# Two-layer trunk of windowed attention and gated state-space mixing with layer norm

A Trainium2 kernel in Tile, and a series of changes to it. Each change is traced through the code, then its result is given.

The kernel runs two layers over 2,048 tokens in four chunks of 512, keeping the layer's activations in `h_dram` between the layers. Each chunk stages its input as high and low F32R parts, projects it on the Tensor engine with three matmuls per product, and then runs windowed attention and a state-space scan for each half. Results leave PSUM through the Scalar and Vector engines, and the output projections accumulate into the `racc` tiles, which are layer-normed and stored by DMA. Weights are loaded through the three-slot tags `wr`, `wh` and `wl`, while `kcar`, `halo` and `state` carry values from chunk to chunk. The framework derives every semaphore from the recorded tile accesses, and the pool slots bound how far one step may run ahead of another.

## The inputs

The reference program's inputs, by name, type and shape:

~~~text
x: float32 [1, 2048, 1024]
w_in: float32 [2, 1024, 5136]
conv_w: float32 [2, 4, 1536]
conv_b: float32 [2, 1536]
dt_bias: float32 [2, 16]
a_log: float32 [2, 16]
d_skip: float32 [2, 16]
ssm_norm_w: float32 [2, 1024]
sinks: float32 [2, 16]
w_out: float32 [2, 2048, 1024]
ln_g: float32 [2, 1024]
ln_b: float32 [2, 1024]
~~~

## The kernel

This version passes the check below.

~~~python
from contextlib import ExitStack
import numpy as np
import concourse.bass as bass
import concourse.tile as tile
from concourse import mybir
from concourse.masks import make_identity
from concourse._compat import with_exitstack
F32 = mybir.dt.float32
F32R = mybir.dt.float32r
BF16 = mybir.dt.bfloat16
U8 = mybir.dt.uint8
AF = mybir.ActivationFunctionType
ALU = mybir.AluOpType
AX = mybir.AxisListType
P = 128
D = 1024
SEQ = 2048
DEPTH = 2
CH = 512
NCH = SEQ // CH
NB = CH // P
KT = D // P
ALPHA = (2.0 * DEPTH) ** 0.25
EPS = 1e-5
NEG = -1.0e30
WP = 512
GB = 1
@with_exitstack
def trunk(ctx, tc, a):
    nc = tc.nc
    PS = bass.MemoryType.PSUM
    const = ctx.enter_context(tc.tile_pool(name="const", bufs=1))
    lay = ctx.enter_context(tc.tile_pool(name="lay", bufs=2))
    xp = ctx.enter_context(tc.tile_pool(name="xp", bufs=1))
    wp = ctx.enter_context(tc.tile_pool(name="wp", bufs=3))
    ap_ = ctx.enter_context(tc.tile_pool(name="attn", bufs=2))
    sp = ctx.enter_context(tc.tile_pool(name="ssm", bufs=1))
    tp = ctx.enter_context(tc.tile_pool(name="tmp", bufs=2))
    sm = ctx.enter_context(tc.tile_pool(name="small", bufs=2))
    dram = ctx.enter_context(tc.tile_pool(name="dram", bufs=1, space=bass.MemoryType.DRAM))
    ps_acc = ctx.enter_context(tc.tile_pool(name="ps_acc", bufs=4, space=PS))
    ps_cm = ctx.enter_context(tc.tile_pool(name="ps_cm", bufs=2, space=PS))
    ps_mx = ctx.enter_context(tc.tile_pool(name="ps_mx", bufs=2, space=PS))
    def bank(pool, name):
        return pool.tile([P, 512], F32, name=name, tag="bank")
    h_dram = [dram.tile([CH, D], F32, name=f"h{c}") for c in range(NCH)]
    def w_load(src, n):
        t = wp.tile([P, WP], F32, name="wr")
        t = t[:, 0:n]
        nc.sync.dma_start(out=t if len(src.shape) == 2 else t.rearrange("p (k n) -> p k n", k=src.shape[1]), in_=src)
        return t
    ident = const.tile([P, P], F32, name="ident")
    make_identity(nc, ident)
    triu = const.tile([P, P], F32, name="triu")
    nc.sync.dma_start(out=triu, in_=a["triu"])
    triq = const.tile([P, P], F32, name="triq")
    nc.vector.tensor_scalar(out=triq, in0=triu, scalar1=0.25, scalar2=None, op0=ALU.mult)
    ones = const.tile([P, P], F32, name="ones")
    nc.vector.memset(ones, 1.0)
    low = const.tile([P, P], U8, name="low")
    nc.vector.tensor_copy(out=low, in_=w_load(a["low"], P))
    dh = const.tile([P, 16], F32, name="dh")
    nc.sync.dma_start(out=dh, in_=a["dh"])
    selc = const.tile([P, NB, P], F32R, name="selc")
    selc_f = w_load(a["selc"], 512)
    nc.vector.tensor_copy(out=selc, in_=selc_f.rearrange("p (c l) -> p c l", c=NB))
    zero = wp.tile([P, WP], F32, name="wr")[:, 0:192]
    nc.vector.memset(zero, 0.0)
    mhalf = const.tile([P, NB], F32, name="mhalf")
    nc.vector.memset(mhalf, -0.5)
    vw = []
    for i in range(3):
        pair = []
        for s in "hl":
            t = const.tile([P, 192], F32R, name=f"vw{s}{i}")
            nc.vector.tensor_copy(out=t, in_=zero)
            pair.append(t)
        vw.append(pair)
    kcar = [const.tile([P, 2, P], F32R, name=f"kc{i}") for i in range(4)]
    state = [const.tile([P, 512], F32, name=f"st{i}") for i in range(2)]
    halo = const.tile([P, 12, 3], F32, name="halo")
    cnt = {"w": 0, "vw": 0}
    def split(dst_h, dst_l, src, eng):
        if eng == "act":
            nc.scalar.copy(out=dst_h, in_=src)
        elif eng == "pool":
            nc.gpsimd.tensor_copy(out=dst_h, in_=src)
        else:
            nc.vector.tensor_copy(out=dst_h, in_=src)
        nc.vector.tensor_tensor(out=dst_l, in0=src, in1=dst_h.bitcast(F32), op=ALU.subtract)
    def w_split(dsrc, n, scale=None):
        src = w_load(dsrc, n)
        h = wp.tile([P, WP], F32R, name="wh")
        l = wp.tile([P, WP], F32R, name="wl")
        hs, ls = h[:, 0:n], l[:, 0:n]
        if scale is None:
            cnt["w"] += 1
            split(hs, ls, src, "act" if cnt["w"] % 4 == 0 else "pool")
        else:
            nc.scalar.activation(out=hs, in_=src, func=AF.Copy, scale=scale)
            nc.vector.scalar_tensor_tensor(out=ls, in0=src, scalar=scale, in1=hs.bitcast(F32),
                                           op0=ALU.mult, op1=ALU.subtract)
        return hs, ls
    def layer_consts(L):
        c = {}
        t = lay.tile([P, 64], F32, name="rows")
        nc.sync.dma_start(out=t, in_=a["rows"][L])
        c["dtb"] = t[:, 0:16]
        c["aexp"] = lay.tile([P, 16], F32, name="aexp")
        nc.scalar.activation(out=c["aexp"], in_=t[:, 16:32], func=AF.Exp)
        c["dsk"] = lay.tile([P, 16], F32, name="dsk")
        nc.vector.tensor_scalar(out=c["dsk"], in0=t[:, 32:48], scalar1=0.5, scalar2=None, op0=ALU.mult)
        c["nsink"] = lay.tile([P, 16], F32, name="nsink")
        nc.vector.tensor_scalar(out=c["nsink"], in0=t[:, 48:64], scalar1=-1.0, scalar2=None, op0=ALU.mult)
        c["conv"] = lay.tile([P, 12, 5], F32, name="conv")
        nc.sync.dma_start(out=c["conv"], in_=a["conv"][L])
        c["nw"] = lay.tile([P, 8], F32, name="nw")
        nc.sync.dma_start(out=c["nw"], in_=a["nw"][L])
        return c
    def x_tiles():
        xh = [xp.tile([P, 4, CH], F32R, name=f"xh{i}") for i in range(2)]
        xl = [xp.tile([P, 4, CH], F32R, name=f"xl{i}") for i in range(2)]
        return xh, xl
    def stage_x(L, c):
        xh, xl = x_tiles()
        if L == 0:
            for k in range(KT):
                src = w_load(a["xT"][c][:, k, :], CH)
                split(xh[k // 4][:, k % 4, :], xl[k // 4][:, k % 4, :], src, "act")
        else:
            for b in range(NB):
                for kk in range(2):
                    r = w_load(h_dram[c][b * P:(b + 1) * P, kk * 512:(kk + 1) * 512], 512)
                    ps = bank(ps_mx, "ps_xt")
                    for k in range(4):
                        o = k * P
                        nc.tensor.transpose(out=ps[:, k * P:(k + 1) * P], in_=r[:, o:o + P], identity=ident)
                    pv = ps.rearrange("p (k t) -> p k t", k=4)
                    split(xh[kk][:, :, b * P:(b + 1) * P], xl[kk][:, :, b * P:(b + 1) * P], pv, "act")
        X = [(xh[k // 4][:, k % 4, :], xl[k // 4][:, k % 4, :]) for k in range(KT)]
        racc = []
        for b in range(NB):
            r = xp.tile([P, D], F32, name=f"racc{b}")
            src = a["xtok"][c * CH + b * P:c * CH + (b + 1) * P, :] if L == 0 else h_dram[c][b * P:(b + 1) * P, :]
            nc.sync.dma_start(out=r, in_=src)
            racc.append(r)
        return X, racc
    def proj_cm(X, wsrc, ps):
        for half in range(2):
            wh, wl = w_split(wsrc[:, half * 4:half * 4 + 4, :], 512)
            for kk in range(4):
                k = half * 4 + kk
                xh, xl = X[k]
                s = slice(kk * P, (kk + 1) * P)
                nc.tensor.matmul(out=ps, lhsT=wh[:, s], rhs=xh, start=(k == 0), stop=False)
                nc.tensor.matmul(out=ps, lhsT=wh[:, s], rhs=xl, start=False, stop=False)
                nc.tensor.matmul(out=ps, lhsT=wl[:, s], rhs=xh, start=False, stop=(k == KT - 1))
    def proj_tok(X, banks, k, wh, wl):
        for b in range(NB):
            xh, xl = X[k]
            s = slice(b * P, (b + 1) * P)
            nc.tensor.matmul(out=banks[b], lhsT=xh[:, s], rhs=wh, start=(k == 0), stop=False)
            nc.tensor.matmul(out=banks[b], lhsT=xh[:, s], rhs=wl, start=False, stop=False)
            nc.tensor.matmul(out=banks[b], lhsT=xl[:, s], rhs=wh, start=False, stop=(k == KT - 1))
    def stage_vdt(L, lc, X):
        banks = [bank(ps_acc, "ps_v") for _ in range(NB)]
        for k in range(KT):
            wh, wl = w_split(a["wvdt"][L][:, k, :], 272)
            proj_tok(X, [t[:, 0:272] for t in banks], k, wh, wl)
        vr = []
        dtr = sm.tile([P, NB, 16], F32, name="dtr", bufs=1)
        for b in range(NB):
            nc.vector.tensor_tensor(out=dtr[:, b, :], in0=banks[b][:, 256:272], in1=lc["dtb"], op=ALU.add)
            v = ap_.tile([P, 256], F32, name="vr", bufs=5)
            nc.scalar.copy(out=v, in_=banks[b][:, 0:256])
            vr.append(v)
        x = dtr.rearrange("p b h -> p (b h)")
        def t64(name):
            return sm.tile([P, 64], F32, name=name, bufs=1 if name[:2] in ("sp", "dt") and name not in ("dte", "dth") else 2)
        e, s, s2, q = t64("sp_e"), t64("sp_s"), t64("sp_s2"), t64("sp_q")
        nc.scalar.activation(out=e, in_=x, func=AF.Abs)
        nc.scalar.activation(out=e, in_=e, func=AF.Exp, scale=-1.0)
        nc.vector.tensor_scalar(out=s, in0=e, scalar1=2.0, scalar2=None, op0=ALU.add)
        nc.vector.reciprocal(out=s, in_=s)
        nc.vector.tensor_tensor(out=s, in0=s, in1=e, op=ALU.mult)
        nc.vector.tensor_tensor(out=s2, in0=s, in1=s, op=ALU.mult)
        nc.vector.tensor_scalar(out=q, in0=s2, scalar1=1.0 / 15, scalar2=None, op0=ALU.mult)
        for n in (13, 11, 9, 7, 5, 3):
            nc.vector.scalar_tensor_tensor(out=q, in0=q, scalar=1.0 / n, in1=s2, op0=ALU.add, op1=ALU.mult)
        nc.vector.scalar_tensor_tensor(out=q, in0=q, scalar=1.0, in1=s, op0=ALU.add, op1=ALU.mult)
        nc.vector.tensor_scalar(out=s, in0=x, scalar1=0.0, scalar2=None, op0=ALU.max)
        dt = t64("dt")
        nc.vector.scalar_tensor_tensor(out=dt, in0=q, scalar=2.0, in1=s, op0=ALU.mult, op1=ALU.add)
        da = sm.tile([P, 2, NB, 16], F32, name="da", bufs=1)
        nc.vector.scalar_tensor_tensor(out=da[:, 0], in0=dt.rearrange("p (b h) -> p b h", b=NB), scalar=-1.0,
                                       in1=lc["aexp"].unsqueeze(1).broadcast_to([P, NB, 16]),
                                       op0=ALU.mult, op1=ALU.mult)
        nc.vector.tensor_copy(out=da[:, 1], in_=da[:, 0])
        daf = da.rearrange("p u b h -> p (u b h)")
        ps = bank(ps_mx, "ps_da")
        nc.tensor.matmul(out=ps[:, 0:64], lhsT=triu, rhs=daf[:, 0:64], start=True, stop=True)
        nc.tensor.matmul(out=ps[:, 64:128], lhsT=ones, rhs=daf[:, 0:64], start=True, stop=True)
        nc.tensor.matmul(out=ps[:, 128:256], lhsT=daf, rhs=triu, start=True, stop=True)
        d = {}
        d["nacs"] = t64("nacs")
        nc.vector.tensor_scalar(out=d["nacs"], in0=ps[:, 0:64], scalar1=-1.0, scalar2=None, op0=ALU.mult)
        d["expA"] = t64("expA")
        nc.scalar.activation(out=d["expA"], in_=ps[:, 0:64], func=AF.Exp)
        nc.vector.tensor_scalar(out=d["expA"], in0=d["expA"], scalar1=0.5, scalar2=None, op0=ALU.mult)
        d["cdec"] = t64("cdec")
        nc.scalar.activation(out=d["cdec"], in_=ps[:, 64:128], func=AF.Exp)
        d["dte"] = t64("dte")
        nc.vector.tensor_tensor(out=d["dte"], in0=ps[:, 64:128], in1=d["nacs"], op=ALU.add)
        nc.scalar.activation(out=d["dte"], in_=d["dte"], func=AF.Exp)
        nc.vector.scalar_tensor_tensor(out=d["dte"], in0=d["dte"], scalar=0.25, in1=dt, op0=ALU.mult, op1=ALU.mult)
        d["dth"] = t64("dth")
        nc.vector.tensor_scalar(out=d["dth"], in0=dt, scalar1=0.5, scalar2=None, op0=ALU.mult)
        at = sm.tile([P, P], F32R, name="acsT")
        nc.vector.tensor_copy(out=at, in_=ps[:, 128:256])
        nc.vector.tensor_tensor(out=at[64:128], in0=ps[64:128, 128:256], in1=at.bitcast(F32)[64:128], op=ALU.subtract)
        d["acsT"] = at
        return vr, d
    def stage_k(L, c, pr, X):
        ps = bank(ps_cm, "ps_k")
        proj_cm(X, a["wcm"][L, pr], ps)
        kts = []
        for i in range(2):
            kv = 2 * pr + i
            kt = ap_.tile([P, 2, P + CH], F32R, name="kt", bufs=2)
            kf = kt.bitcast(F32)
            s, o = (slice(0, 64), slice(64, 128)) if i == 0 else (slice(64, 128), slice(0, 64))
            if c > 0:
                nc.gpsimd.tensor_copy(out=kt[:, :, 0:P], in_=kcar[kv].bitcast(F32))
            nc.scalar.copy(out=kt[s, 0, P:], in_=ps[s])
            nc.vector.tensor_tensor(out=kt[s, 1, P:], in0=ps[s], in1=kf[s, 0, P:], op=ALU.subtract)
            nc.scalar.copy(out=kt[o, 0, P:], in_=ps[s])
            nc.vector.tensor_copy(out=kt[o, 1, P:], in_=kf[s, 1, P:])
            nc.gpsimd.tensor_copy(out=kcar[kv], in_=kf[:, :, CH:CH + P])
            kts.append(kt)
        return kts
    def silu2(ps, name, pool, tag, bufs):
        th = tp.tile([P, 512], F32, name="th", bufs=1)
        nc.scalar.activation(out=th, in_=ps, func=AF.Tanh, scale=0.5)
        z = pool.tile([P, 512], F32, name=name, tag=tag, bufs=bufs)
        nc.vector.scalar_tensor_tensor(out=z, in0=th, scalar=1.0, in1=ps, op0=ALU.add, op1=ALU.mult)
        return z
    def proj_a(L, kv, X):
        qs, zs = [], []
        for j in range(2):
            ps = bank(ps_cm, "ps_q")
            proj_cm(X, a["wcm"][L, 2 + kv * 2 + j], ps)
            q = ap_.tile([P, 2, CH], F32R, name="q", bufs=3)
            qf = q.bitcast(F32)
            u, v = slice(0, 64), slice(64, 128)
            nc.scalar.activation(out=q[u, 0], in_=ps[u], func=AF.Copy, scale=0.125)
            nc.scalar.activation(out=q[v, 1], in_=ps[v], func=AF.Copy, scale=0.125)
            nc.vector.scalar_tensor_tensor(out=q[v, 0], in0=ps[u], scalar=0.125, in1=qf[u, 0],
                                           op0=ALU.mult, op1=ALU.subtract)
            nc.vector.scalar_tensor_tensor(out=q[u, 1], in0=ps[v], scalar=0.125, in1=qf[v, 1],
                                           op0=ALU.mult, op1=ALU.subtract)
            qs.append(q)
        for j in range(2):
            ps = bank(ps_cm, "ps_z")
            proj_cm(X, a["wcm"][L, 10 + kv * 2 + j], ps)
            zs.append(silu2(ps, "zsa", ap_, "zsa", 3))
        return qs, zs
    def v_window(v, kv):
        w = vw[cnt["vw"] % 3]
        cnt["vw"] += 1
        s = v[:, kv * 64:(kv + 1) * 64]
        nc.gpsimd.tensor_copy(out=w[0][:, 64:128], in_=s)
        nc.gpsimd.tensor_tensor(out=w[1][:, 64:128], in0=s, in1=w[0].bitcast(F32)[:, 64:128], op=ALU.subtract)
        return w
    def mix_a(L, lc, c, kv, vr, vprev, kt, qs, zs, mixt):
        bias = ap_.tile([P, 4, P], F32, name="bias", bufs=1)
        nc.sync.dma_start(out=bias, in_=a["bias"][kv])
        ns = lc["nsink"][:, kv * 4:kv * 4 + 4]
        wprev = v_window(vprev, kv) if c > 0 else None
        for b in range(NB):
            first = c == 0 and b == 0
            s4 = tp.tile([P, 4, P], F32, name="e4", bufs=3)
            if first:
                nc.gpsimd.memset(s4, NEG)
            blk = slice(b * P, (b + 1) * P)
            for j in range(2):
                ps = bank(ps_mx, "ps_s").rearrange("p (h u k) -> p h u k", h=2, u=2)
                for i in range(2):
                    if first:
                        ko, ks = ps[:, i, 1, :], slice(P, 2 * P)
                    else:
                        ko, ks = ps[:, i].rearrange("p u k -> p (u k)"), slice(b * P, b * P + 2 * P)
                    nc.tensor.matmul(out=ko, lhsT=qs[j][:, i, blk], rhs=kt[:, 0, ks], start=True, stop=False)
                    nc.tensor.matmul(out=ko, lhsT=qs[j][:, i, blk], rhs=kt[:, 1, ks], start=False, stop=True)
                sj = s4[:, 2 * j:2 * j + 2, :]
                if not first:
                    nc.scalar.copy(out=sj, in_=ps[:, :, 0, :])
                nc.vector.copy_predicated(out=sj, mask=low.unsqueeze(1).broadcast_to([P, 2, P]), data=ps[:, :, 1, :])
            m = sm.tile([P, 4], F32, name="m")
            for h in range(4):
                nc.vector.tensor_tensor_reduce(out=s4[:, h, :], in0=s4[:, h, :], in1=bias[:, h, :], scale=1.0,
                                               scalar=-3.0e38, op0=ALU.add, op1=ALU.max, accum_out=m[:, h:h + 1])
            nm = sm.tile([P, 4], F32, name="nm")
            nc.vector.scalar_tensor_tensor(out=nm, in0=m, scalar=-1.0, in1=ns, op0=ALU.mult, op1=ALU.min)
            es = sm.tile([P, 4], F32, name="es")
            nc.vector.tensor_tensor(out=es, in0=nm, in1=ns, op=ALU.subtract)
            nc.scalar.activation(out=es, in_=es, func=AF.Exp)
            den = sm.tile([P, 4], F32, name="den")
            for h in range(4):
                nc.scalar.activation(out=s4[:, h, :], in_=s4[:, h, :], func=AF.Exp, bias=nm[:, h:h + 1],
                                     accum_out=den[:, h:h + 1])
            nc.vector.tensor_tensor(out=den, in0=den, in1=es, op=ALU.add)
            nc.vector.reciprocal(out=den, in_=den)
            nc.vector.scalar_tensor_tensor(out=s4, in0=s4, scalar=0.5, in1=den.unsqueeze(2).broadcast_to([P, 4, P]),
                                           op0=ALU.mult, op1=ALU.mult)
            pt = bank(ps_mx, "ps_pt")
            for h in range(4):
                nc.tensor.transpose(out=pt[:, h * P:(h + 1) * P], in_=s4[:, h, :], identity=ident)
            ph = tp.tile([P, 4, P], F32R, name="fh")
            pl = tp.tile([P, 4, P], F32R, name="fl")
            split(ph, pl, pt.rearrange("p (h q) -> p h q", h=4), "act")
            wcur = v_window(vr[b], kv)
            terms = []
            if not first:
                gh = tp.tile([P, 4, P], F32R, name="gh", bufs=GB)
                gl = tp.tile([P, 4, P], F32R, name="gl", bufs=GB)
                for o, i in ((gh, ph), (gl, pl)):
                    nc.gpsimd.affine_select(out=o, in_=i.bitcast(F32), pattern=[[0, 4], [-1, P]],
                                            compare_op=ALU.is_ge, fill=0.0, base=-1, channel_multiplier=1)
                for i in (ph, pl):
                    nc.gpsimd.affine_select(out=i, in_=i.bitcast(F32), pattern=[[0, 4], [1, P]],
                                            compare_op=ALU.is_ge, fill=0.0, base=0, channel_multiplier=-1)
                terms += [(wprev[0], gh), (wprev[1], gh), (wprev[0], gl)]
            terms += [(wcur[0], ph), (wcur[1], ph), (wcur[0], pl)]
            po = bank(ps_mx, "ps_o")[:, 0:256].rearrange("p (j q) -> p j q", j=2)
            n = 0
            for w, pp in terms:
                for i in range(2):
                    nc.tensor.matmul(out=po, lhsT=w[:, 64 - 64 * i:192 - 64 * i],
                                     rhs=pp[:, i::2, :], start=(n == 0), stop=(n == 2 * len(terms) - 1))
                    n += 1
            t = tp.tile([P, 2, P], F32, name="yy")
            for j in range(2):
                nc.vector.tensor_tensor(out=t[:, j, :], in0=po[:, j, :], in1=zs[j][:, blk], op=ALU.mult)
            e0 = (kv % 2) * 2
            nc.scalar.copy(out=mixt[b][:, 0, e0:e0 + 2, :], in_=t)
            nc.vector.tensor_tensor(out=mixt[b][:, 1, e0:e0 + 2, :], in0=t,
                                    in1=mixt[b].bitcast(F32)[:, 0, e0:e0 + 2, :], op=ALU.subtract)
            wprev = wcur
    def new_mixt():
        return [xp.tile([P, 2, 4, P], F32R, name="mixt", bufs=4) for _ in range(NB)]
    def out_proj(L, grp, mixt, racc, evac, nw=None):
        for dh in range(2):
            banks = [bank(ps_acc, "ps_out") for _ in range(NB)]
            for e in range(4):
                wh, wl = w_split(a["wo"][L, grp, dh][:, e, :], 512, None if nw is None else nw[:, e:e + 1])
                for b in range(NB):
                    mh, ml = mixt[b][:, 0, e, :], mixt[b][:, 1, e, :]
                    nc.tensor.matmul(out=banks[b], lhsT=mh, rhs=wh, start=(e == 0), stop=False)
                    nc.tensor.matmul(out=banks[b], lhsT=mh, rhs=wl, start=False, stop=False)
                    nc.tensor.matmul(out=banks[b], lhsT=ml, rhs=wh, start=False, stop=(e == 3))
            for b in range(NB):
                evac(b, racc[b][:, dh * 512:(dh + 1) * 512], banks[b])
    def proj_s(L, lc, c, g, X, d):
        o = {}
        cl = {}
        xs_tok = sp.tile([P, NB, 512], F32, name="xs_tok")
        bt = [sp.tile([P, NB, P], F32R, name=f"bt{s}") for s in "hl"]
        for i in (4, 5, 0, 1, 2, 3):
            ti = g * 6 + i
            ps = bank(ps_cm, "ps_xbc")
            proj_cm(X, a["wcm"][L, 18 + ti], ps)
            raw = sp.tile([P, CH + 3], F32, name="craw", bufs=2)
            if c == 0:
                nc.gpsimd.memset(raw[:, 0:3], 0.0)
            else:
                nc.gpsimd.tensor_copy(out=raw[:, 0:3], in_=halo[:, ti, :])
            nc.scalar.copy(out=raw[:, 3:], in_=ps)
            nc.gpsimd.tensor_copy(out=halo[:, ti, :], in_=raw[:, CH:CH + 3])
            cw = lc["conv"][:, ti, :]
            acc = sp.tile([P, CH], F32, name="cacc", bufs=2)
            nc.scalar.activation(out=acc, in_=ps, func=AF.Identity, scale=cw[:, 3:4], bias=cw[:, 4:5])
            for j in range(3):
                nc.vector.scalar_tensor_tensor(out=acc, in0=raw[:, j:j + CH], scalar=cw[:, j:j + 1], in1=acc,
                                               op0=ALU.mult, op1=ALU.add)
            th = tp.tile([P, 512], F32, name="th", bufs=1)
            nc.scalar.activation(out=th, in_=acc, func=AF.Tanh, scale=0.5)
            nc.vector.scalar_tensor_tensor(out=acc, in0=th, scalar=1.0, in1=acc, op0=ALU.add, op1=ALU.mult)
            cl[i] = acc
            if i != 5:
                pt = bank(ps_mx, "ps_xt2")
                for b in range(NB):
                    nc.tensor.transpose(out=pt[:, b * P:(b + 1) * P], in_=acc[:, b * P:(b + 1) * P], identity=ident)
                pv = pt.rearrange("p (b n) -> p b n", b=NB)
                if i == 4:
                    split(bt[0], bt[1], pv, "act")
                else:
                    nc.scalar.copy(out=xs_tok[:, :, i * P:(i + 1) * P], in_=pv)
            else:
                ch_, cl_ = [sp.tile([P, CH], F32R, name=f"ct{s}") for s in "hl"]
                split(ch_, cl_, acc, "pool")
                pc = bank(ps_mx, "ps_cb")
                for b in range(NB):
                    s = slice(b * P, (b + 1) * P)
                    nc.tensor.matmul(out=pc[:, s], lhsT=cl[4][:, s], rhs=acc[:, s], start=True, stop=True)
                cbm = sp.tile([P, NB, P], F32, name="cbm")
                nc.vector.tensor_tensor(out=cbm, in0=pc.rearrange("p (b l) -> p b l", b=NB),
                                        in1=triq.unsqueeze(1).broadcast_to([P, NB, P]), op=ALU.mult)
                o["cbm"] = cbm
                o["ct"] = (ch_, cl_)
        o["bt"] = bt
        o["xs"] = xs_tok
        banks = [bank(ps_acc, "ps_zs") for _ in range(NB)]
        for k in range(KT):
            wh, wl = w_split(a["wz"][L, g][:, k, :], 512)
            proj_tok(X, banks, k, wh, wl)
        o["zs"] = [silu2(banks[b], "zss", sp, "zss", 4) for b in range(NB)]
        return o
    def mix_s(L, lc, c, g, d, o, mixt):
        sel = [sp.tile([P, 4, P], F32R, name=f"sel{u}") for u in range(2)]
        for u in range(2):
            h0 = g * 8 + u * 4
            nc.gpsimd.tensor_tensor(out=sel[u], in0=d["acsT"].bitcast(F32).unsqueeze(1).broadcast_to([P, 4, P]),
                                    in1=dh[:, h0:h0 + 4].unsqueeze(2).broadcast_to([P, 4, P]), op=ALU.mult)
        ssq = sm.tile([P, NB], F32, name="ssq")
        for b in range(NB):
            blk = slice(b * P, (b + 1) * P)
            hs = slice(b * 16 + g * 8, b * 16 + g * 8 + 8)
            first = c == 0 and b == 0
            last = c == NCH - 1 and b == NB - 1
            xs = o["xs"][:, b, :].rearrange("p (h q) -> p h q", h=8)
            def bc(t):
                return t.unsqueeze(2).broadcast_to([P, 8, 64])
            xdt = tp.tile([P, 8, 64], F32, name="xx")
            nc.gpsimd.tensor_tensor(out=xdt, in0=xs, in1=bc(d["dth"][:, hs]), op=ALU.mult)
            yd = None
            es = []
            for u in range(2):
                pe = bank(ps_mx, "ps_e")
                nc.tensor.matmul(out=pe, lhsT=selc[:, b, :], rhs=sel[u], start=True, stop=True)
                e4 = tp.tile([P, 4, P], F32, name="e4", bufs=3)
                for h in range(4):
                    q = b * 16 + g * 8 + u * 4 + h
                    nc.vector.tensor_scalar(out=e4[:, h, :], in0=pe[:, h * P:(h + 1) * P],
                                            scalar1=d["nacs"][:, q:q + 1], scalar2=0.0, op0=ALU.add, op1=ALU.min)
                nc.scalar.activation(out=e4, in_=e4, func=AF.Exp)
                eng = nc.vector if u == 0 else nc.gpsimd
                eng.tensor_tensor(out=e4, in0=e4, in1=o["cbm"][:, b, :].unsqueeze(1).broadcast_to([P, 4, P]),
                                  op=ALU.mult)
                es.append(e4)
            yd = bank(ps_mx, "ps_yd")
            for h in range(8):
                nc.tensor.matmul(out=yd[:, h * 64:(h + 1) * 64], lhsT=es[h // 4][:, h % 4, :], rhs=xdt[:, h, :],
                                 start=True, stop=True)
            y = tp.tile([P, 512], F32, name="yy", bufs=2)
            yv = y.rearrange("p (h q) -> p h q", h=8)
            nc.gpsimd.tensor_tensor(out=yv, in0=xs, in1=bc(lc["dsk"][:, g * 8:g * 8 + 8]), op=ALU.mult)
            nc.vector.tensor_tensor(out=y, in0=y, in1=yd, op=ALU.add)
            if not first:
                sh = tp.tile([P, 512], F32R, name="gh", bufs=GB)
                sl = tp.tile([P, 512], F32R, name="gl", bufs=GB)
                split(sh, sl, state[g], "act")
                yo = bank(ps_mx, "ps_yo")
                ch_, cl_ = o["ct"]
                nc.tensor.matmul(out=yo, lhsT=ch_[:, blk], rhs=sh, start=True, stop=False)
                nc.tensor.matmul(out=yo, lhsT=ch_[:, blk], rhs=sl, start=False, stop=False)
                nc.tensor.matmul(out=yo, lhsT=cl_[:, blk], rhs=sh, start=False, stop=True)
                t1 = tp.tile([P, 8, 64], F32, name="xx")
                nc.vector.tensor_tensor(out=t1, in0=yo.rearrange("p (h q) -> p h q", h=8), in1=bc(d["expA"][:, hs]),
                                        op=ALU.mult)
                nc.gpsimd.tensor_tensor(out=yv, in0=yv, in1=t1, op=ALU.add)
            if not last:
                xd = tp.tile([P, 8, 64], F32, name="xx")
                nc.gpsimd.tensor_tensor(out=xd, in0=xs, in1=bc(d["dte"][:, hs]), op=ALU.mult)
                xh = tp.tile([P, 512], F32R, name="fh")
                xl = tp.tile([P, 512], F32R, name="fl")
                split(xh, xl, xd.rearrange("p h q -> p (h q)"), "act")
                stp = bank(ps_mx, "ps_st")
                bh, bl = o["bt"]
                nc.tensor.matmul(out=stp, lhsT=bh[:, b, :], rhs=xh, start=True, stop=False)
                nc.tensor.matmul(out=stp, lhsT=bh[:, b, :], rhs=xl, start=False, stop=False)
                nc.tensor.matmul(out=stp, lhsT=bl[:, b, :], rhs=xh, start=False, stop=True)
                sv = state[g].rearrange("p (h q) -> p h q", h=8)
                if first:
                    nc.vector.tensor_copy(out=state[g], in_=stp)
                else:
                    nc.gpsimd.tensor_tensor(out=sv, in0=sv, in1=bc(d["cdec"][:, hs]), op=ALU.mult)
                    nc.vector.tensor_tensor(out=state[g], in0=state[g], in1=stp, op=ALU.add)
            nc.gpsimd.tensor_tensor(out=y, in0=y, in1=o["zs"][b], op=ALU.mult)
            junk = tp.tile([P, 512], F32, name="th", bufs=1)
            nc.scalar.activation(out=junk, in_=y, func=AF.Square, accum_out=ssq[:, b:b + 1])
            pg = bank(ps_mx, "ps_g")
            for e in range(4):
                nc.tensor.transpose(out=pg[:, e * P:(e + 1) * P], in_=y[:, e * P:(e + 1) * P], identity=ident)
            split(mixt[b][:, 0], mixt[b][:, 1], pg.rearrange("p (e t) -> p e t", e=4), "act")
        rstd = sm.tile([P, NB], F32, name="rstd")
        nc.vector.tensor_scalar(out=rstd, in0=ssq, scalar1=1.0 / 2048, scalar2=EPS, op0=ALU.mult, op1=ALU.add)
        nc.gpsimd.tensor_tensor(out=rstd, in0=rstd, in1=mhalf, op=ALU.pow)
        nc.vector.tensor_scalar(out=rstd, in0=rstd, scalar1=0.5, scalar2=None, op0=ALU.mult)
        return rstd
    def norm_store(L, c, racc):
        for b in range(NB):
            r = racc[b]
            st = sm.tile([P, 2, 6], F32, name="bst")
            for i in range(2):
                nc.vector.bn_stats(out=st[:, i, :], in_=r[:, i * 512:(i + 1) * 512])
            mv = sm.tile([P, 2], F32, name="bmv")
            nc.vector.bn_aggr(out=mv, in_=st)
            rs = sm.tile([P, 1], F32, name="brs")
            nc.vector.tensor_scalar(out=rs, in0=mv[:, 1:2], scalar1=EPS, scalar2=None, op0=ALU.add)
            nc.gpsimd.tensor_tensor(out=rs, in0=rs, in1=mhalf[:, 0:1], op=ALU.pow)
            nc.vector.tensor_scalar(out=r, in0=r, scalar1=mv[:, 0:1], scalar2=rs, op0=ALU.subtract, op1=ALU.mult)
        for i in range(2):
            cs = slice(i * 512, (i + 1) * 512)
            gt = w_load(a["lng"][L][:, cs], 512)
            bt = w_load(a["lnb"][L][:, cs], 512)
            for b in range(NB):
                r = racc[b][:, cs]
                nc.gpsimd.tensor_tensor(out=r, in0=r, in1=gt, op=ALU.mult)
                nc.gpsimd.tensor_tensor(out=r, in0=r, in1=bt, op=ALU.add)
                if L == DEPTH - 1:
                    dst = a["out"][c * CH + b * P:c * CH + (b + 1) * P, cs]
                else:
                    dst = h_dram[c][b * P:(b + 1) * P, cs]
                nc.sync.dma_start(out=dst, in_=r)
    for L in range(DEPTH):
        lc = layer_consts(L)
        vprev = None
        for c in range(NCH):
            X, racc = stage_x(L, c)
            vr, d = stage_vdt(L, lc, X)
            for half in range(2):
                kts = stage_k(L, c, half, X)
                mixt = new_mixt()
                for i in range(2):
                    kv = half * 2 + i
                    qs, zs = proj_a(L, kv, X)
                    mix_a(L, lc, c, kv, vr, vprev, kts[i], qs, zs, mixt)
                def ev_a(b, r, ps, half=half):
                    if half == 0:
                        nc.vector.scalar_tensor_tensor(out=r, in0=r, scalar=ALPHA, in1=ps, op0=ALU.mult, op1=ALU.add)
                    else:
                        nc.vector.tensor_tensor(out=r, in0=r, in1=ps, op=ALU.add)
                out_proj(L, half, mixt, racc, ev_a)
                o = proj_s(L, lc, c, half, X, d)
                mixt = new_mixt()
                rstd = mix_s(L, lc, c, half, d, o, mixt)
                def ev_s(b, r, ps, rstd=rstd):
                    nc.vector.scalar_tensor_tensor(out=r, in0=ps, scalar=rstd[:, b:b + 1], in1=r,
                                                   op0=ALU.mult, op1=ALU.add)
                out_proj(L, 2 + half, mixt, racc, ev_s, lc["nw"][:, half * 4:half * 4 + 4])
            vprev = vr[NB - 1]
            norm_store(L, c, racc)
def _layout(x, w_in, conv_w, conv_b, dt_bias, a_log, d_skip, ssm_norm_w, sinks, w_out, ln_g, ln_b):
    f = np.float32
    x = np.asarray(x, f)[0]
    w_in = np.asarray(w_in, f)
    w_out = np.asarray(w_out, f)
    A = {}
    A["xT"] = x.T.reshape(KT, P, NCH, CH).transpose(2, 1, 0, 3)
    A["xtok"] = x
    cols = [1024 + 128 * i for i in range(2)] + [128 * i for i in range(8)] + [1536 + 128 * i for i in range(8)]
    for g in range(2):
        cols += [3584 + g * 512 + 128 * i for i in range(4)] + [4608 + g * 128, 4864 + g * 128]
    wk = w_in.reshape(DEPTH, KT, P, -1).transpose(0, 2, 1, 3)
    A["wcm"] = np.stack([wk[:, :, :, s:s + P] for s in cols], 1)
    A["wvdt"] = np.concatenate([wk[..., 1280:1536], wk[..., 5120:5136]], -1)
    A["wz"] = np.stack([wk[..., 2560 + g * 512:3072 + g * 512] for g in range(2)], 1)
    A["wo"] = w_out.reshape(DEPTH, 4, 4, P, 2, 512).transpose(0, 1, 4, 3, 2, 5)
    rows = np.concatenate([np.asarray(t, f) for t in (dt_bias, a_log, d_skip, sinks)], 1)
    A["rows"] = np.broadcast_to(rows[:, None, :], (DEPTH, P, 64))
    cv = np.concatenate([np.asarray(conv_w, f), np.asarray(conv_b, f)[:, None, :]], 1)
    order = []
    for g in range(2):
        order += [g * 512 + 128 * i for i in range(4)] + [1024 + g * 128, 1280 + g * 128]
    A["conv"] = np.stack([cv[:, :, s:s + P] for s in order], 1).transpose(0, 3, 1, 2)
    A["nw"] = np.asarray(ssm_norm_w, f).reshape(DEPTH, 8, P).transpose(0, 2, 1)
    A["lng"] = np.broadcast_to(np.asarray(ln_g, f)[:, None, :], (DEPTH, P, D))
    A["lnb"] = np.broadcast_to(np.asarray(ln_b, f)[:, None, :], (DEPTH, P, D))
    slopes = np.exp2(-8.0 * np.arange(1, 17, dtype=f) / 16).astype(f)
    i = np.arange(P)
    dist = ((i[:, None] - i[None, :]) % P).astype(f)
    A["bias"] = (-(slopes.reshape(4, 1, 4, 1) * dist[None, :, None, :])).astype(f)
    A["triu"] = (i[:, None] <= i[None, :]).astype(f)
    A["low"] = (i[None, :] <= i[:, None]).astype(f)
    r = np.arange(P)
    A["dh"] = (r[:, None] % 16 == np.arange(16)[None, :]).astype(f)
    A["selc"] = np.repeat(((r[:, None] % 64) // 16 == np.arange(4)[None, :]).astype(f), P, axis=1)
    return {k: np.ascontiguousarray(v) for k, v in A.items()}
def kernel(**inputs):
    import concourse.bacc as bacc
    from concourse.bass_utils import run_bass_kernel_spmd
    nc = bacc.Bacc("TRN2", target_bir_lowering=False, num_devices=1)
    arrays = _layout(**inputs)
    a = {n: nc.dram_tensor(n, v.shape, mybir.dt.from_np(v.dtype), kind="ExternalInput").ap()
         for n, v in arrays.items()}
    a["out"] = nc.dram_tensor("out", (SEQ, D), F32, kind="ExternalOutput").ap()
    with tile.TileContext(nc) as tc:
        trunk(tc, a)
    r = run_bass_kernel_spmd(nc, [arrays], core_ids=[0])
    return r.results[0]["out"].reshape(1, SEQ, D)
~~~

## The check

Each version is built for the chip and then run in the instruction-level simulator with its race detector on. The run must end, and the outputs must be finite and agree with the reference within bounds. A version can fail by a data race (a PSUM bank conflict among them), a semaphore race, a deadlock, NaN or inf, wrong values, a read of memory that it has not written, or a refusal by the build. The simulator fills memory that was never written with NaN and refuses most reads of bytes that still belong to an earlier tile. Tile gives a tile its slot at its first write; tiles of one tag take their slots in the order in which the code first writes them, while other ready work may be reordered; a deadlock over slots is found when the kernel is built.

## Change 1, to the kernel above

~~~diff
--- before.py
+++ after.py
@@ -58,7 +58,7 @@
     ones = const.tile([P, P], F32, name="ones")
     nc.vector.memset(ones, 1.0)
     low = const.tile([P, P], U8, name="low")
-    nc.vector.tensor_copy(out=low, in_=w_load(a["low"], P))
+    nc.sync.dma_start(out=low, in_=a["low"])
     dh = const.tile([P, 16], F32, name="dh")
     nc.sync.dma_start(out=dh, in_=a["dh"])
     selc = const.tile([P, NB, P], F32R, name="selc")
@@ -168,7 +168,7 @@
             wh, wl = w_split(a["wvdt"][L][:, k, :], 272)
             proj_tok(X, [t[:, 0:272] for t in banks], k, wh, wl)
         vr = []
-        dtr = sm.tile([P, NB, 16], F32, name="dtr", bufs=1)
+        dtr = sm.tile([P, NB, 16], F32, name="dtr")
         for b in range(NB):
             nc.vector.tensor_tensor(out=dtr[:, b, :], in0=banks[b][:, 256:272], in1=lc["dtb"], op=ALU.add)
             v = ap_.tile([P, 256], F32, name="vr", bufs=5)
@@ -176,7 +176,7 @@
             vr.append(v)
         x = dtr.rearrange("p b h -> p (b h)")
         def t64(name):
-            return sm.tile([P, 64], F32, name=name, bufs=1 if name[:2] in ("sp", "dt") and name not in ("dte", "dth") else 2)
+            return sm.tile([P, 64], F32, name=name, bufs=1 if name.startswith("sp") else 2)
         e, s, s2, q = t64("sp_e"), t64("sp_s"), t64("sp_s2"), t64("sp_q")
         nc.scalar.activation(out=e, in_=x, func=AF.Abs)
         nc.scalar.activation(out=e, in_=e, func=AF.Exp, scale=-1.0)
@@ -191,7 +191,7 @@
         nc.vector.tensor_scalar(out=s, in0=x, scalar1=0.0, scalar2=None, op0=ALU.max)
         dt = t64("dt")
         nc.vector.scalar_tensor_tensor(out=dt, in0=q, scalar=2.0, in1=s, op0=ALU.mult, op1=ALU.add)
-        da = sm.tile([P, 2, NB, 16], F32, name="da", bufs=1)
+        da = sm.tile([P, 2, NB, 16], F32, name="da")
         nc.vector.scalar_tensor_tensor(out=da[:, 0], in0=dt.rearrange("p (b h) -> p b h", b=NB), scalar=-1.0,
                                        in1=lc["aexp"].unsqueeze(1).broadcast_to([P, NB, 16]),
                                        op0=ALU.mult, op1=ALU.mult)
@@ -377,7 +377,7 @@
             nc.scalar.copy(out=raw[:, 3:], in_=ps)
             nc.gpsimd.tensor_copy(out=halo[:, ti, :], in_=raw[:, CH:CH + 3])
             cw = lc["conv"][:, ti, :]
-            acc = sp.tile([P, CH], F32, name="cacc", bufs=2)
+            acc = sp.tile([P, CH], F32, name="cacc", bufs=3)
             nc.scalar.activation(out=acc, in_=ps, func=AF.Identity, scale=cw[:, 3:4], bias=cw[:, 4:5])
             for j in range(3):
                 nc.vector.scalar_tensor_tensor(out=acc, in0=raw[:, j:j + CH], scalar=cw[:, j:j + 1], in1=acc,
@@ -440,12 +440,11 @@
                 e4 = tp.tile([P, 4, P], F32, name="e4", bufs=3)
                 for h in range(4):
                     q = b * 16 + g * 8 + u * 4 + h
-                    nc.vector.tensor_scalar(out=e4[:, h, :], in0=pe[:, h * P:(h + 1) * P],
-                                            scalar1=d["nacs"][:, q:q + 1], scalar2=0.0, op0=ALU.add, op1=ALU.min)
-                nc.scalar.activation(out=e4, in_=e4, func=AF.Exp)
-                eng = nc.vector if u == 0 else nc.gpsimd
-                eng.tensor_tensor(out=e4, in0=e4, in1=o["cbm"][:, b, :].unsqueeze(1).broadcast_to([P, 4, P]),
-                                  op=ALU.mult)
+                    nc.scalar.activation(out=e4[:, h, :], in_=pe[:, h * P:(h + 1) * P], func=AF.Exp,
+                                         bias=d["nacs"][:, q:q + 1])
+                nc.vector.scalar_tensor_tensor(out=e4, in0=e4, scalar=1.0,
+                                               in1=o["cbm"][:, b, :].unsqueeze(1).broadcast_to([P, 4, P]),
+                                               op0=ALU.min, op1=ALU.mult)
                 es.append(e4)
             yd = bank(ps_mx, "ps_yd")
             for h in range(8):
@@ -581,7 +580,7 @@
     dist = ((i[:, None] - i[None, :]) % P).astype(f)
     A["bias"] = (-(slopes.reshape(4, 1, 4, 1) * dist[None, :, None, :])).astype(f)
     A["triu"] = (i[:, None] <= i[None, :]).astype(f)
-    A["low"] = (i[None, :] <= i[:, None]).astype(f)
+    A["low"] = (i[None, :] <= i[:, None]).astype(np.uint8)
     r = np.arange(P)
     A["dh"] = (r[:, None] % 16 == np.arange(16)[None, :]).astype(f)
     A["selc"] = np.repeat(((r[:, None] % 64) // 16 == np.arange(4)[None, :]).astype(f), P, axis=1)
~~~

The change loads `low` as bytes by DMA, adds buffers for `dtr`, `da`, `dt` and `cacc`, and in `mix_s` exponentiates straight from `pe`, applying the bound afterwards as a minimum with 1.0. Two things are to be checked: whether the enlarged pools still fit in an SBUF partition, and whether every unbounded `e4` value becomes finite and correct before it is multiplied by `cbm`.

`small` gives two slots per tag unless a line says otherwise. A second slot for `dtr`, `dt` and `da` adds 256 + 256 + 512 bytes, and with slots rounded up to 32 bytes the pool needs 7,296 bytes per partition. The seven SBUF pools opened before it need 17,280, 1,472, 65,536, 18,432, 35,840, 41,024 (`ssm`, with 2,048 for the third `cacc` slot) and 28,672, together 208,256. The Trainium skill, on its page "SBUF — State Buffer", gives about 208 KiB usable per partition, or 212,992 bytes. At most 4,736 remain for `small`, so the pool cannot be placed.

The second place holds a further fault. `pe` plus `nacs` is positive where the free token precedes the partition's token, and Exp now runs before the bound of 1.0, so nothing keeps its result finite. That fault needs an executed instruction. The pool is placed while the kernel is built, so the build refuses the version first.

Verdict: the build refuses it.

Result: the version was refused by the build.

~~~text
ValueError: Not enough space for pool "small" with 7.125 kb per partition, max_allocated=0 in MemoryType.SB. There was 4.46875 kb per partition left
  Pool allocated at kernel.py:39
  line 597, in kernel: trunk(tc, a)
~~~

## Change 2, to the kernel above

~~~diff
--- before.py
+++ after.py
@@ -58,7 +58,7 @@
     ones = const.tile([P, P], F32, name="ones")
     nc.vector.memset(ones, 1.0)
     low = const.tile([P, P], U8, name="low")
-    nc.vector.tensor_copy(out=low, in_=w_load(a["low"], P))
+    nc.sync.dma_start(out=low, in_=a["low"])
     dh = const.tile([P, 16], F32, name="dh")
     nc.sync.dma_start(out=dh, in_=a["dh"])
     selc = const.tile([P, NB, P], F32R, name="selc")
@@ -176,7 +176,7 @@
             vr.append(v)
         x = dtr.rearrange("p b h -> p (b h)")
         def t64(name):
-            return sm.tile([P, 64], F32, name=name, bufs=1 if name[:2] in ("sp", "dt") and name not in ("dte", "dth") else 2)
+            return sm.tile([P, 64], F32, name=name, bufs=1 if name.startswith("sp") else 2)
         e, s, s2, q = t64("sp_e"), t64("sp_s"), t64("sp_s2"), t64("sp_q")
         nc.scalar.activation(out=e, in_=x, func=AF.Abs)
         nc.scalar.activation(out=e, in_=e, func=AF.Exp, scale=-1.0)
@@ -581,7 +581,7 @@
     dist = ((i[:, None] - i[None, :]) % P).astype(f)
     A["bias"] = (-(slopes.reshape(4, 1, 4, 1) * dist[None, :, None, :])).astype(f)
     A["triu"] = (i[:, None] <= i[None, :]).astype(f)
-    A["low"] = (i[None, :] <= i[:, None]).astype(f)
+    A["low"] = (i[None, :] <= i[:, None]).astype(np.uint8)
     r = np.arange(P)
     A["dh"] = (r[:, None] % 16 == np.arange(16)[None, :]).astype(f)
     A["selc"] = np.repeat(((r[:, None] % 64) // 16 == np.arange(4)[None, :]).astype(f), P, axis=1)
~~~

The change stores `low` as uint8 on the host, loads it by DMA directly into its U8 tile, and rewrites the buffer rule in `t64` so that only names starting with "sp" get one buffer. Two things are to be checked: whether the tiles whose count changes under the new `t64` rule still fit in SBUF, and whether the DRAM array and tile for `low` agree in dtype and shape.

`t64` makes `sp_e`, `sp_s`, `sp_s2`, `sp_q`, `dt`, `nacs`, `expA`, `cdec`, `dte` and `dth`. The old rule gave one slot to the four `sp_` names and to `dt`; the new rule gives one to the four only. So `dt` alone changes, from one slot of 256 bytes to two, while `dtr` and `da` keep `bufs=1`. With slots rounded up to 32 bytes, `small` takes 6,528 bytes per partition. The seven SBUF pools before it take 17,280 + 1,472 + 65,536 + 18,432 + 35,840 + 38,976 + 28,672 = 206,208. The sum, 212,736, is under the about 208 KiB (212,992 bytes) that the Trainium skill gives as usable on "SBUF — State Buffer".

`A["low"]` is a 128 × 128 uint8 array, `np.ascontiguousarray` keeps its dtype, and `mybir.dt.from_np(v.dtype)` declares the DRAM tensor from it. The tile is `[P, P]` in U8, so `nc.sync.dma_start` moves bytes without a cast. They are 1 and 0, the values that the conversion from 1.0 and 0.0 produced, and `copy_predicated` waits on this DMA as the tile's only writer.

Verdict: it passes the check.

Result: the version passed the check.

## Change 3, on top of change 2

~~~diff
--- before.py
+++ after.py
@@ -176,7 +176,7 @@
             vr.append(v)
         x = dtr.rearrange("p b h -> p (b h)")
         def t64(name):
-            return sm.tile([P, 64], F32, name=name, bufs=1 if name.startswith("sp") else 2)
+            return sm.tile([P, 64], F32, name=name, bufs=1 if name[:2] in ("sp", "dt") and name not in ("dte", "dth") else 2)
         e, s, s2, q = t64("sp_e"), t64("sp_s"), t64("sp_s2"), t64("sp_q")
         nc.scalar.activation(out=e, in_=x, func=AF.Abs)
         nc.scalar.activation(out=e, in_=e, func=AF.Exp, scale=-1.0)
@@ -440,12 +440,11 @@
                 e4 = tp.tile([P, 4, P], F32, name="e4", bufs=3)
                 for h in range(4):
                     q = b * 16 + g * 8 + u * 4 + h
-                    nc.vector.tensor_scalar(out=e4[:, h, :], in0=pe[:, h * P:(h + 1) * P],
-                                            scalar1=d["nacs"][:, q:q + 1], scalar2=0.0, op0=ALU.add, op1=ALU.min)
-                nc.scalar.activation(out=e4, in_=e4, func=AF.Exp)
-                eng = nc.vector if u == 0 else nc.gpsimd
-                eng.tensor_tensor(out=e4, in0=e4, in1=o["cbm"][:, b, :].unsqueeze(1).broadcast_to([P, 4, P]),
-                                  op=ALU.mult)
+                    nc.scalar.activation(out=e4[:, h, :], in_=pe[:, h * P:(h + 1) * P], func=AF.Exp,
+                                         bias=d["nacs"][:, q:q + 1])
+                nc.vector.scalar_tensor_tensor(out=e4, in0=e4, scalar=1.0,
+                                               in1=o["cbm"][:, b, :].unsqueeze(1).broadcast_to([P, 4, P]),
+                                               op0=ALU.min, op1=ALU.mult)
                 es.append(e4)
             yd = bank(ps_mx, "ps_yd")
             for h in range(8):
~~~

The change restores the earlier buffer rule in `t64` and, in `mix_s`, exponentiates straight from `pe` with `nacs` as bias, applying the bound afterwards as a minimum with 1.0 fused with the `cbm` multiply. Two things are to be checked: whether every `e4` value is finite before it meets `cbm`, and whether the single `dt` slot is free when the next chunk writes it.

`pe` holds, in every partition, the running sum A(l) of `da` for the token l along the free dimension, and `nacs` holds −A(m) for the partition's token m. `da` is −`dt`·`aexp`, so A falls with the token, and for l < m the exponent A(l) − A(m) is a positive sum of up to 127 steps. In the version it starts from, `scalar2=0.0` with `op1=ALU.min` capped it before Exp. Now Exp reads the raw sum, and fp32 overflows above about 88.7. A mean step of 0.70 over 127 tokens gives 88.9; softplus at 0 with `aexp` = 1 is already 0.69, and no line limits either factor. The Exp write into `e4` becomes inf, which the check counts as a failure. In plain arithmetic the later minimum would give 1.0 and the zeros of `cbm` would erase it, but the inf has been written by then.

The `dt` slot is sound: its readers, the Vector instructions that write `da`, `dte` and `dth`, all lie inside `stage_vdt`, and `d` keeps only the derived tiles. For its slot, the next chunk's write waits for those reads, which precede it in the code.

Verdict: it produces NaN or inf.

Result: the version produced NaN or inf.

~~~text
NonfiniteError: dt.float32@ps_e_2037_set+256:[[512, 128], [1, 128]]_acted has 31 nonfinite elements, 0.189208984375%
~~~
